# A change to a kernel

A Trainium2 kernel in raw Bass. Each change is traced through the code before it is run; then its result is given, and at the end why.

## The inputs

From the reference program:

~~~python
D_MODEL = 1024
BATCH = 1
SEQ = 512
DEPTH = 2
HEAD_DIM = 64
D_MIX = D_MODEL
DN_HEADS = 6
DN_WIDTH = DN_HEADS * HEAD_DIM
FX_HEADS = 6
FX_WIDTH = FX_HEADS * HEAD_DIM
POOL_GROUPS = 4
POOL_WIDTH = D_MIX - DN_WIDTH - FX_WIDTH
POOL_GROUP_DIM = POOL_WIDTH // POOL_GROUPS
POOL_WINDOWS = (2, 4, 8, 16)
CONV_WIDTH = 4
DN_CHUNK = 64
FX_BLOCK = 128
D_FF = 2816
N_EXPERTS = 8
TOP_K = 2
D_FF_EXPERT = 1536
N_DENSE = (DEPTH + 1) // 2
N_MOE = DEPTH // 2
EPS = 1e-6
N_IN = 4 * DN_WIDTH + 2 * DN_HEADS + 3 * FX_WIDTH + FX_HEADS + POOL_WIDTH
F32 = jnp.float32
DEPTH_2 = 1
CHUNK = 64
N_MEM = 256
A_HEADS = 8
A_HEAD_DIM = 64
A_WIDTH = A_HEADS * A_HEAD_DIM
DECAY_LORA = 64
AAA_LORA = 64
GATE_LORA = 128
LNX_EPS = 64e-5
B_BLOCKS = 8
B_WIDTH = 512
B_BLOCK_DIM = B_WIDTH // B_BLOCKS
B_CONV = 4
LRU_C = 8.0
X_HEADS = 4
X_HEAD_DIM = D_MODEL // X_HEADS
FFN_CONV = 3
NORM_EPS = 1e-6
RWKV_COLS = 3 * A_WIDTH + DECAY_LORA + AAA_LORA + GATE_LORA
_drawn_inputs = setup_inputs
def setup_inputs(seed=0):
    out = dict(first_inputs(seed))
    for name, value in second_inputs(seed + 1).items():
        if name != "x":
            out[name + "_2"] = value
    return out
def setup_inputs(seed=0):
    import zlib
    import numpy as np
    out = dict(_drawn_inputs(seed))
    spreads = {}
    factors = {'fx_qnorm': 3.849,
     'fx_knorm': 3.444,
     'b_in_2': 2.725,
     'k_k_2': 8.0,
     'k_a_2': 3.254,
     'lnx_g_2': 4.09,
     'lnx_b_2': 8.0,
     'conv_b_b_2': 3.892,
     'b_rg_a_2': 8.0,
     'b_rg_x_2': 8.0,
     'norm_x_g_2': 8.0,
     'norm_mem_g_2': 7.849,
     'ffn_conv_b_2': 33.618,
     'norm_ffn_g_2': 8.0}
    for name, (base, spread) in spreads.items():
        noise = np.random.default_rng([zlib.crc32(name.encode()), seed]).standard_normal(out[name].shape)
        drawn = base * np.exp(spread * noise) if base else spread * noise
        out[name] = __import__('jax').numpy.asarray(drawn.astype(out[name].dtype))
    for name, factor in factors.items():
        out[name] = (out[name] * factor).astype(out[name].dtype)
    return out
~~~

## The kernel

This version passes the check below. Parts that the changes do not touch are left out, as marked.

~~~python
import math
from contextlib import ExitStack
import concourse.bass as bass
from concourse import mybir
F32 = mybir.dt.float32
F32R = mybir.dt.float32r
ALU = mybir.AluOpType
ACT = mybir.ActivationFunctionType
AX = mybir.AxisListType
P = 128
T = 512
D = 1024
DT = D // P
TT = T // P
HD = 64
CH = 64
NCH = T // CH
# ... lines 18 to 30 left out
def turn_identity(m, pe, out, n):
    for _ in range(n):
        pe.transpose(out, m.ident[:, :], m.ident[:, :])
# ... lines 34 to 42 left out
    def sem(self, name):
        s = self.m.free_sems.pop() if self.m.free_sems else self.nc.alloc_semaphore(f"{name}_{self.what}_{len(self.sems)}")
        self.sems.append(s)
        return s
# ... lines 47 to 89 left out
def setup_phase(m, persist):
# ... lines 91 to 94 left out
    m.early = Early(m, EARLY_AT)
# ... lines 96 to 101 left out
    m.act_hi = persist.sb("act_hi", [P, DT, T], F32R)
    m.lo_at = -(-nc.sbuf_base // 32) * 32
    m.act_lo = persist.sb("act_lo", [P, DT, T], F32R)
    m.eps = persist.sb("eps", [P, 1])
    mask_buffers(m, persist)
    with Phase(m, "setup") as ph:
        stage = ph.sb("stage", [P, stages, P])
        xs = ph.sb("xs", [P, TT, D])
        ps = ph.banks()
# ... lines 111 to 115 left out
        for names, src, n, width, twice in rows:
            for v, name in enumerate(names):
                m.columns[name] = at + v * n
            done = 0
# ... lines 120 to 147 left out
        jobs = [(m.xT[:, k, :], k, T) for k in range(DT)] + [(m.params[:, s * P:(s + 1) * P], s, P) for s in range(stages)]
# ... lines 149 to 162 left out
        def _(dve):
            for n in range(0, len(jobs), 2):
                dst, bank, w = jobs[n]
# ... lines 166 to 168 left out
        def _(act):
# ... lines 170 to 172 left out
            for n in range(1, len(jobs), 2):
                dst, bank, w = jobs[n]
                act.wait_ge(turned, n + 1)
                act.activation(dst, ps[:, bank, 0:w], ACT.Copy).then_inc(copied_odd, 1)
# ... lines 177 to 179 left out
class Deferred:
    def __init__(self, m, ph, ps, x, gain, hi, lo, n=T, full=None, rstd=None, keep=None):
        self.m, self.x, self.gain, self.hi, self.lo, self.n = m, x, gain, hi, lo, n
        self.known = rstd is not None
        self.rstd = rstd if self.known else keep if keep is not None else ph.sb("rstd", [P, n])
        self.hi_done, self.done = ph.sem("x_rounded"), ph.sem("x_split")
        if not self.known:
            self.sq = full if full is not None else ph.sb("sq", [P, DT, n])
            self.sums = ps[:, 0, 0:n]
            self.squared, self.added, self.added_high, self.added_all, self.summed, self.root = (
                ph.sem(s) for s in ("squared", "added", "added_high", "added_all", "summed", "root"))
    def ready(self, t):
        return t + 1
# ... lines 193 to 200 stand in the diff
            for k in range(DT):
                act.activation(self.sq[:, k, :], self.x[:, k, :], ACT.Square).then_inc(self.squared, 1)
    def root_of_sums(self, act):
        if not self.known:
# ... lines 205 to 217 left out
            dve.wait_ge(self.added, DT // 2 - 1)
            dve.wait_ge(self.added_high, DT // 2 - 1)
            dve.tensor_tensor(self.sq[:, 0, :], self.sq[:, 0, :], self.sq[:, DT // 2, :], ALU.add).then_inc(self.added_all, 1)
    def sum_up(self, pe):
# ... lines 222 to 229 stand in the diff
    def rest_tiles(self, dve):
        if not self.known:
            high = DT // 2
            for n, k in enumerate(range(high + 1, DT)):
# ... lines 234 to 236 left out
                dve.tensor_tensor(self.sq[:, high, :], self.sq[:, high, :], self.sq[:, k, :], ALU.add).then_inc(self.added_high, 1)
    def root_ready(self, dve):
        if not self.known:
            dve.wait_ge(self.root, 2)
class Split:
    late = ()
    def __init__(self, ph, tiles, hi, lo):
        self.tiles, self.hi, self.lo = tiles, hi, lo
# ... lines 245 to 255 stand in the diff
        pass
    def rest_tiles(self, dve):
        pass
    def root_of_sums(self, act):
        pass
    def add_up(self, pool):
        pass
    def add_all(self, dve):
        pass
    def sum_up(self, pe):
        pass
    def root_ready(self, dve):
# ... lines 268 to 280 stand in the diff
            act.activation(self.hi[:, t, :], self.z[:, t, :], ACT.Copy).then_inc(self.rounded, 1)
    def rest_tiles(self, dve):
        dve.wait_ge(self.rooted, 1)
        for t in self.late:
            dve.tensor_tensor(self.z[:, t, :], self.z[:, t, :], self.logs[:, t, :], ALU.mult).then_inc(self.scaled, 1)
        for t in self.late:
            dve.wait_ge(self.rounded, t + 1)
            dve.tensor_tensor(self.lo[:, t, :], self.z[:, t, :], self.hi[:, t, :].bitcast(F32), ALU.subtract).then_inc(self.done, 1)
def norm_of(m, gain, hi=None, lo=None, full=None, rstd=None, keep=None):
    return lambda ph, ps: Deferred(m, ph, ps, m.xT, gain, m.act_hi if hi is None else hi, m.act_lo if lo is None else lo,
                                   full=full, rstd=rstd, keep=keep)
# ... lines 292 to 296 left out
class Early:
    def __init__(self, m, at):
        self.tile = m.nc.alloc_sbuf_tensor_at("early", [P, EARLY], F32, offset=at)
        self.landed, self.sent = m.nc.alloc_semaphore("early_landed"), 0
    def load(self, sp, sources):
        kt, width, at = sources[0].shape[1], sum(src.shape[2] for src in sources), 0
# ... lines 303 to 306 left out
    def view(self, kt, width):
        return self.tile[:, 0:kt * width].rearrange("p (k n) -> p k n", k=kt)
class Job:
    def __init__(self, groups, nf, load, hi, lo, dve, act=None, kt=DT, n=T, loads=(1, 1), after=None, tiles_a_group=1):
        self.groups, self.nf, self.load, self.hi, self.lo = groups, nf, load, hi, lo
        self.dve, self.act, self.kt, self.n, self.loads = dve, act, kt, n, loads
        self.after, self.tiles_a_group = after, tiles_a_group
        self.taken, self.base, self.begin, self.needs, self.by_rows = None, None, None, None, False
        self.heads = halves_of(nf)[0]
# ... lines 316 to 318 left out
    def view(self, buffer, q):
        if self.by_rows:
            size = self.heads * self.nf * P
            return buffer[:, q * size:(q + 1) * size].rearrange("p (k n) -> p k n", k=self.heads)
        tiles = self.half(q)
        return buffer[:, self.kt * P * tiles.start:self.kt * P * tiles.stop].rearrange("p (k n) -> p k n", k=self.kt)
# ... lines 325 to 340 left out
def dense_phase(m, make_jobs, what="dense", first=None, then=None, slot_size=SLOT):
    nc = m.nc
    with Phase(m, what) as ph:
        raw = [ph.sb(f"raw{s}", [P, slot_size]) for s in range(2)]
        w_hi = [ph.sb(f"w_hi{s}", [P, slot_size], F32R) for s in range(2)]
        w_lo = [ph.sb(f"w_lo{s}", [P, slot_size], F32R) for s in range(2)]
        ps = ph.banks()
# ... lines 348 to 353 stand in the diff
        early_landed = m.early.sent
        block = ph.enter_context(nc.Block())
        group0, land0 = [], []
        g = 0
        at = [[0, 0], [0, 0]]
        for job in jobs:
            group0.append(g)
            land0.append([list(x) for x in at])
# ... lines 362 to 371 left out
        def bank(j, k):
            return 4 * ((group0[j] + k) % 2)
        def is_early(j, i, k):
            return j == 0 and k == 0 and isinstance(i, int) and i == 0
        def raw_view(j, i, k, q):
            if q == 0 and is_early(j, i, k):
# ... lines 378 to 383 stand in the diff
                def body(i, k, j=j, job=job):
                    slot, unit, _ = place(j, i, k)
                    sp.wait_ge(split, unit * 2 + 2)
                    sources = job.load(i * 2 + k)
                    assert len(sources) == sum(job.loads)
                    for q in range(2):
                        first = 0
                        if q == 0 and is_early(j, i, k):
                            sp.nop().then_inc(landed[slot][q], 16)
                            continue
                        for src in sources[:job.loads[0]] if q == 0 else sources[job.loads[0]:]:
                            width = src.shape[2]
                            sp.dma_start(job.view(raw[slot], q)[:, :, first:first + width], src).then_inc(landed[slot][q], 16)
                            first += width
                over_groups(sp, job.groups, body, peel=j == 0 or job.begin is not None, middle=job.begin)
            if then:
                sp.wait_ge(split, 5)
                m.early.load(sp, then)
        if first:
            @block.gpsimd
            def _(pool):
                first.add_up(pool)
# ... lines 406 to 414 stand in the diff
            for j, job in enumerate(jobs):
                looped = (job.groups - 1) // 2
                peeled = bool(first) and j == 0 and looped > 0
                def pair(i, j=j, begins=False):
                    split_group(j, i, 1)
                    if begins:
                        after_second(eng)
                        if extra:
                            extra(eng, 0, -1)
                        split_group(j, i + 1, 0)
                        at_first(eng)
                    if extra and isinstance(i, int):
                        extra(eng, j, 2 * i)
                    empty(j, i, 0)
                    if not begins:
                        split_group(j, i + 1, 0)
                    if extra and isinstance(i, int):
                        extra(eng, j, 2 * i + 1)
                    empty(j, i, 1)
                if peeled:
                    pair(0, begins=True)
                if looped - peeled > 1:
                    with eng.Fori(int(peeled), looped) as i:
                        pair(i)
                elif looped - peeled:
                    pair(int(peeled))
                for g in range(2 * looped, job.groups):
                    if g + 1 < job.groups:
                        split_group(j, (g + 1) // 2, (g + 1) % 2)
                    elif j + 1 < len(jobs):
                        split_group(j + 1, 0, 0)
                    if first and j == 0 and g == 0:
                        after_second(eng)
                        at_first(eng)
                    if extra:
                        extra(eng, j, g)
                    empty(j, g // 2, g % 2)
        @block.scalar
        def _(act):
            def round_unit(j, i, k, halves=(0, 1)):
                slot, unit, land = place(j, i, k)
                act.wait_ge(full, unit + 1)
                for q in halves:
                    if q == 0 and is_early(j, i, k):
                        act.wait_ge(m.early.landed, early_landed)
                    act.wait_ge(landed[slot][q], land[q])
                    act.activation(jobs[j].view(w_hi[slot], q), raw_view(j, i, k, q), ACT.Copy).then_inc(rounded, 1)
            def empty(j, i, k):
# ... lines 463 to 469 stand in the diff
            dve.nop().then_inc(split, 4)
            dve.nop().then_inc(taken, 2)
            def rest_unit(j, i, k, halves=(0, 1)):
                slot, unit, _ = place(j, i, k)
                for q in halves:
                    dve.wait_ge(rounded, unit * 2 + (q + 1))
                    dve.tensor_tensor(jobs[j].view(w_lo[slot], q), raw_view(j, i, k, q), jobs[j].view(w_hi[slot], q).bitcast(F32),
                                      ALU.subtract).then_inc(split, 1)
            def empty(j, i, k):
# ... lines 479 to 489 stand in the diff
                    if aside and j == 0 and begins:
                        aside.tensor(pe, 0, 0, -1)
                    pe.wait_ge(taken, i * 2 + (group0[j] + k + 1))
                    slot, unit, _ = place(j, i, k)
                    for f in range(2 if job.by_rows else 0):
                        out = ps[:, bank(j, k) + f, 0:job.nf * P]
                        for t in range(job.kt):
                            q, at = t // job.heads, t % job.heads
                            if f == 0 and at == 0:
                                pe.wait_ge(split, unit * 2 + (q + 5))
                            hi, lo = (job.view(w[slot], q)[:, at, :] for w in (w_hi, w_lo))
                            x_hi, x_lo = (x[:, t, f * P:(f + 1) * P] for x in (job.hi, job.lo))
                            pe.matmul(out, x_hi, lo, start=t == 0, stop=False)
                            pe.matmul(out, x_lo, hi, start=False, stop=False)
                            last = pe.matmul(out, x_hi, hi, start=False, stop=t == job.kt - 1)
# ... lines 505 to 513 stand in the diff
                        out = ps[:, bank(j, k) + f, 0:job.n]
                        for t in tiles:
                            x_hi, x_lo = job.hi[:, t, :], job.lo[:, t, :]
                            if begins and f == 0:
                                if j == 0 and first and (not late or t in late):
                                    pe.wait_ge(first.done, first.ready(t))
                                if job.after is not None and t % job.tiles_a_group == 0:
                                    pe.wait_ge(taken, 2 + group0[job.after] + t // job.tiles_a_group + 1)
                            at = f - job.half(q).start
                            cols = slice(at * P, (at + 1) * P)
                            begin, end = t == passes[0][0], t == passes[-1][-1]
# ... lines 525 to 568 left out
def ffn_phase(m, then):
    gate, up, down = m.ins["ffn_gate"][0], m.ins["ffn_up"][0], m.ins["ffn_down"][0]
    half = 11
    def jobs(ph, ps, norm):
        buffers, jobs = swiglu_buffers(ph, half), []
# ... lines 574 to 581 left out
    m.before = persist.sb("before", [P, CH])
# ... lines 583 to 603 left out
    def keep(view, base, pattern, mult, op=ALU.is_ge, fill=0.0):
# ... lines 605 to 629 left out
def chunk_phase(m, r):
    nc = m.nc
    H, pairs = r.heads, r.heads // 2
    L = 6
    with Phase(m, "chunk") as ph:
# ... lines 635 to 637 left out
        ps = ph.banks()
# ... lines 639 to 676 left out
        def _(pe):
# ... lines 678 to 755 left out
            order = [(l, p) for l in range(1, L) for p in range(pairs)]
# ... lines 757 to 831 left out
        ps = ph.banks()
# ... lines 833 to 887 left out
def read_phase(m, r, then):
    nc = m.nc
    pairs = r.heads // 2
    with Phase(m, "read") as ph:
        ps = ph.banks()
        begun, full, kept = ph.sem("begun"), ph.sem("full"), ph.sem("kept")
# ... lines 894 to 931 left out
def turn_part(m, ph, ps, pairs, n=T, banks=8):
    nt = n // P
    tiles = [(src, dst, tile) for src, dst, k in pairs for tile in range(k)]
    turned, kept = ph.sem("turned"), ph.sem("kept")
    def tensor(pe):
        for k, (src, _, tile) in enumerate(tiles):
            if k >= banks:
                pe.wait_ge(kept, k - banks + 1)
            for t in range(nt):
                last = pe.transpose(ps[:, k % banks, t * P:(t + 1) * P], src[:, tile, t * P:(t + 1) * P], m.ident[:, :])
            last.then_inc(turned, 1)
# ... lines 943 to 958 left out
def plain_job(m, w, first, groups, nf, dst, hi=None, lo=None, **more):
    def load(g):
        return two_loads(k_major(w), g * (nf * P) + first, nf)
    def dve(eng, g, b, n):
        size = more.get("n", T)
        view, norm = more["ps"][:, b:b + nf, 0:size], more.get("norm")
# ... lines 965 to 967 left out
    return Job(groups, nf, load, hi if hi is not None else m.act_hi, lo if lo is not None else m.act_lo, dve, n=more.get("n", T))
def add_job(m, w, ps, nf=2):
# ... lines 970 to 978 left out
HALF = DT // 2
COLS = 3 * P
def woven_phase(m, what, make_groups, first, make_aside):
    nc = m.nc
    with Phase(m, what) as ph:
        raw = [m.early.view(HALF, COLS)] + [ph.sb(f"raw{s}", [P, HALF, COLS]) for s in range(1, 3)]
        w_hi = [ph.sb(f"w_hi{s}", [P, HALF, COLS], F32R) for s in range(2)]
        w_lo = [ph.sb(f"w_lo{s}", [P, HALF, COLS], F32R) for s in range(2)]
# ... lines 987 to 993 stand in the diff
        halves = [(g, k) for g in range(len(groups)) for k in range(2)]
        N = len(halves)
        bank = lambda g: 4 * (g % 2)
        early_landed = m.early.sent
        landed_by, total = [], [0, 0, 0]
        for h, (g, _) in enumerate(halves):
            total[h % 3] += 16 * len(groups[g].sources) if h else 0
            landed_by.append(total[h % 3])
        @block.sync
        def _(sp):
            aside.sync(sp)
            for h, (g, k) in enumerate(halves):
                if h == 0:
                    continue
                if h >= 3:
                    sp.wait_ge(split, h - 2)
                at = 0
                for src in groups[g].sources:
                    width = src.shape[2]
                    sp.dma_start(raw[h % 3][:, :, at:at + width], src[:, k * HALF:(k + 1) * HALF, :]).then_inc(landed[h % 3], 16)
                    at += width
                assert at == COLS
        @block.gpsimd
        def _(pool):
            norm.add_up(pool)
            aside.gpsimd(pool)
        @block.scalar
# ... lines 1021 to 1035 stand in the diff
                round_half(h + 2)
                if h == 0:
                    norm.root_of_sums(act)
                aside.scalar(act, h)
        @block.vector
        def _(dve):
            def rest_half(h):
                if h < N:
# ... lines 1044 to 1051 stand in the diff
            for h in range(N):
                rest_half(h + 2)
                g, k = halves[h]
                if g == 0 and k:
                    norm.root_ready(dve)
                if k:
                    dve.wait_ge(full, h + 1)
                    aside.start(dve, g)
                    groups[g].evict(dve, bank(g)).then_inc(taken, 1)
# ... lines 1061 to 1069 stand in the diff
                    for t in range(HALF):
                        x = k * HALF + t
                        if g == 0 and f == 0:
                            pe.wait_ge(norm.done, norm.ready(x))
                        hi, lo = (w[h % 2][:, t, f * P:(f + 1) * P] for w in (w_hi, w_lo))
                        pe.matmul(out, lo, m.act_hi[:, x, :], start=x == 0, stop=False)
                        pe.matmul(out, hi, m.act_lo[:, x, :], start=False, stop=False)
                        last = pe.matmul(out, hi, m.act_hi[:, x, :], start=False, stop=x == DT - 1)
                    if f == 2:
                        last.then_inc(full, 1)
# ... lines 1080 to 1083 left out
def dn_aside(m, ph, ps, taken, l, mix, s, r, fx):
# ... lines 1085 to 1092 left out
    small, late = fab[:, 1:4], fab[:, 3]
# ... lines 1094 to 1098 left out
        ph.sem(n) for n in ("tap", "conv", "silu", "squared", "summed", "logged", "rooted", "normed"))
    (fsquared, fsummed, flogged, frooted, fnormed) = (
        ph.sem(n) for n in ("fsquared", "fsummed", "flogged", "frooted", "fnormed"))
    g_act, g_dve, rows_done, spread, made, turned, kept = (
        ph.sem(n) for n in ("g_act", "g_dve", "rows_done", "spread", "made", "turned", "kept"))
    f_act, f_dve, gated = (ph.sem(n) for n in ("f_act", "f_dve", "gated"))
    masks_done = ph.sem("masks_done") if l == 0 else None
    consts, landed, pooled, p_full, p_kept = (ph.sem(n) for n in ("consts", "landed", "pooled", "p_full", "p_kept"))
# ... lines 1107 to 1158 left out
    def keep(act, n, dst, p, bank=7):
# ... lines 1160 to 1360 left out
    def turn(pe, src, p, bank=7):
# ... lines 1362 to 1431 left out
def forget_attention_part(m, ph, ps, r, fx, masked):
# ... lines 1433 to 1437 left out
        ph.sem(s) for s in ("v_turned", "v_kept", "even_copied", "even_own", "odd_own", "odd_keys"))
    scored, causal, topped, exped, inverse, normed, turned, kept, out_full, out_kept = (
        ph.sem(s) for s in ("scored", "causal", "topped", "exped", "inverse", "normed", "turned", "kept", "out_full", "out_kept"))
    low, high = slice(0, HD), slice(HD, P)
# ... lines 1442 to 1501 left out
    def tensor(pe, n):
        if n == -1:
            for p in range(3):
                if p >= 2:
                    pe.wait_ge(v_kept, p - 1)
                for t in range(TT):
                    last = pe.transpose(ps[:, 4 + p % 2, t * P:(t + 1) * P], v[:, p, t * P:(t + 1) * P], m.ident[:, :])
                last.then_inc(v_turned, 1)
        if n == 0:
            pe.wait_ge(v_kept, 3)
        if 0 <= n < PIECES:
            scores(pe, n)
        if 0 <= n - LAG < PIECES:
            turn_back(pe, n - LAG)
        if n >= LAG + TT and (n - LAG) % TT == 0:
            out_of(pe, (n - LAG) // TT - 1)
# ... lines 1518 to 1571 left out
def dn_core_phase(m, layer, r, fx, ready, then):
    nc = m.nc
    pairs, L = 3, 6
    with Phase(m, "core") as ph:
# ... lines 1576 to 1579 left out
        ps = ph.banks()
# ... lines 1581 to 1589 left out
        weighed, squared, summed, logged, rounded, split = (
# ... lines 1591 to 1609 left out
        order = [(l, p) for l in range(1, L) for p in range(pairs)]
# ... lines 1611 to 1907 left out
def mixer(m, l, then, route=None):
    w = m.ins["w_in"][l]
    with Phase(m, "mix") as mix:
# ... lines 1911 to 1917 left out
        r.heads, r.decayed = 6, True
# ... lines 1919 to 1922 left out
        with Phase(m, "dn") as s:
# ... lines 1924 to 1931 left out
            r.last = s.sb("last", [P, 3, NCH])
            def groups(ph, ps, norm):
                def trio(first, dst):
                    def evict(dve, b):
                        view = ps[:, b:b + 3, :]
# ... lines 1937 to 1969 left out
class Route:
    EARLY = 6
    GAIN = "norm2_1"
    def __init__(self, m):
        self.m = m
        self.h = m.nc.alloc_sbuf_tensor_at("route_h", [P, DT, T], F32, offset=ROUTE_AT)
        self.hi = m.nc.alloc_sbuf_tensor_at("route_hi", [P, DT, T], F32R, offset=ROUTE_AT + DT * T * 4)
        self.ring = m.nc.alloc_sbuf_tensor_at("route_sq", [P, 3, T], F32, offset=ROUTE_AT + 2 * DT * T * 4)
        self.squared, self.added, self.weighted, self.rounded, self.split = (
            m.nc.alloc_semaphore(f"route_{n}") for n in ("squared", "added", "weighted", "rounded", "split"))
    def place_rest(self, at):
        self.end = at + self.EARLY * T * 4
# ... lines 1982 to 2020 left out
def route_phase(m, route, x_tok, x_rows, place, lists, table, slots, spare, piece):
    nc = m.nc
    E, N = EXPERTS, ITEM_COLS
    assert ITEMS <= N
    with Phase(m, "route") as ph:
# ... lines 2026 to 2028 left out
        w_hi, w_lo = ph.sb("w_hi", [P, DT, E], F32R), ph.sb("w_lo", [P, DT, E], F32R)
# ... lines 2030 to 2040 left out
        tiles, more, begin, end = (ph.sb(n, [P, 1]) for n in ("tiles", "more", "begin", "end"))
        mine, shift, before = (ph.sb(n, [P, N]) for n in ("mine", "shift", "before"))
        RUN, PROB, NTH, ONE = (slice(32 * q, 32 * q + E) for q in range(4))
        DEEP = 3 * 32 + E
        ps = ph.banks()
        (consts, filled, parts, summed, root, full, by_expert_done, logits_full, centred, exped, turned, kept, stored) = (
            ph.sem(n) for n in ("consts", "filled", "parts", "summed", "root", "full", "by_expert_done", "logits_full", "centred", "exped",
                                "turned", "kept", "stored"))
# ... lines 2049 to 2052 left out
        RING = 5
# ... lines 2054 to 2139 left out
            pe.wait_ge(v_done, STEPS["tiles"])
# ... lines 2141 to 2211 left out
            assert n == STEPS["tiles"]
# ... lines 2213 to 2233 left out
def experts_phase(m, x_rows, y_rows, place, lists, table, slots, spare, piece, then):
    nc = m.nc
    PAIRS = 3
    A, B = 2 * PAIRS, 4
    U = A + B
    RING = 5
    assert 2 * U % RING == 0
    SLOT_A, SLOT_B = DT * BANK, 6 * BANK
# ... lines 2242 to 2248 left out
        raw = [ph.sb(f"raw{s}", [P, SLOT_A // 2]) for s in range(RING)]
        w_hi = [ph.sb(f"w_hi{s}", [P, SLOT_A], F32R) for s in range(2)]
        w_lo = [ph.sb(f"w_lo{s}", [P, SLOT_A], F32R) for s in range(2)]
# ... lines 2252 to 2261 left out
        ps = ph.banks()
        landed = [ph.sem(f"landed{s}") for s in range(RING)]
        (rounded, split, used, raw_used, picked, listed, list_kept, rows_asked, xg_turned, xg_rounded, xg_done, weighed, way_step, way_made,
         silu_done, h_done, h_turned, ht_rounded, ht_done, ho_done, y_kept_first, y_kept_second, y_asked, y_free, all_sent, tile_turned, tile_added) = (
            ph.sem(s) for s in ("rounded", "split", "used", "raw_used", "picked", "listed", "list_kept", "rows_asked", "xg_turned", "xg_rounded",
                                "xg_done", "weighed", "way_step", "way_made", "silu_done", "h_done", "h_turned", "ht_rounded", "ht_done", "ho_done",
                                "y_kept_first", "y_kept_second", "y_asked", "y_free", "all_sent", "tile_turned", "tile_added"))
# ... lines 2269 to 2352 left out
            def round_half(i, v, q):
                n = halves(v)
                ring = (2 * v + q) % RING
                act.wait_ge(landed[ring], landed_by(i, 2 * v + q))
                if q == 0:
                    act.wait_ge(used, i * U + (v + 1))
                s = slice(q * n, (q + 1) * n)
                act.activation(w_hi[v % 2][:, s], raw[ring][:, 0:n], ACT.Copy).then_inc(rounded, 1)
# ... lines 2361 to 2394 left out
            def rest_half(i, v, q):
                n = halves(v)
                s = slice(q * n, (q + 1) * n)
                dve.wait_ge(rounded, i * (2 * U) + (2 * v + q + 1))
                dve.tensor_tensor(w_lo[v % 2][:, s], raw[(2 * v + q) % RING][:, 0:n], w_hi[v % 2][:, s].bitcast(F32),
                                  ALU.subtract).then_inc(split, 1)
# ... lines 2401 to 2584 left out
class SideTiles:
    def __init__(self, m, gain, rstd, weights, rows, at):
        place = lambda name, shape, offset: m.nc.alloc_sbuf_tensor_at(m.name(name), shape, F32, offset=offset)
        self.m, self.gain, self.rstd, self.weights, self.rows = m, gain, rstd, weights, rows
        low, high = (place(f"side_h{q}", [P, DT // 2, T], (m.hi_at, m.lo_at)[q]) for q in range(2))
# ... lines 2590 to 2593 left out
        self.landed, self.stored = ([m.nc.alloc_semaphore(f"{n}{q}") for q in range(2)] for n in ("side_landed", "side_stored"))
        self.weighted, self.full, self.kept, self.scaled = (
            m.nc.alloc_semaphore(n) for n in ("side_weighted", "side_full", "side_kept", "side_scaled"))
# ... lines 2597 to 2606 left out
    def tensor(self, pe, ps, n, steps=range(DT)):
        for k in steps:
            if n == 0:
                pe.wait_ge(self.weighted, k + 1)
            if k == 0:
                pe.wait_ge(self.landed[n % 2], 16 * (n // 2 + 1))
                if n >= 2:
                    pe.wait_ge(self.kept, n - 1)
            last = pe.matmul(ps[:, 6 + n % 2, :], self.w[n % 2][:, k, :], self.h[k], start=k == 0, stop=k == DT - 1)
            if k == DT - 1:
                last.then_inc(self.full, 1)
# ... lines 2618 to 2622 left out
    def scale(self, pool, n):
        pool.wait_ge(self.kept, n + 1)
        pool.tensor_tensor(self.stage[n % 2][:, :], self.stage[n % 2][:, :], self.rstd[:, :], ALU.mult).then_inc(self.scaled, 1)
# ... lines 2626 to 2631 left out
    gelu, out, landed, conv, lam_a, lam_v, full, sig, v_done, a_done = (
        ph.sem(s) for s in ("gelu", "out", "landed", "conv", "lam_a", "lam_v", "full", "sig", "v_done", "a_done"))
# ... lines 2634 to 2637 left out
    bank = lambda n: n % 6
    def tensor(pe, n):
        j = n % N
        if n == 0:
            pe.wait_ge(landed, 32)
        pe.wait_ge(conv, 4 * (j + 1))
        if n >= 6:
            pe.wait_ge(sig, n - 5)
        w = wx if n >= N else wa
        pe.matmul(ps[0:HD, bank(n), :], w[0:HD, j, :], xb[0:HD, j, :], start=True, stop=True).then_inc(full, 1)
        pe.wait_ge(full, 2 * n + 1)
        pe.matmul(ps[HD:P, bank(n), :], w[HD:P, j, :], xb[HD:P, j, :], start=True, stop=True).then_inc(full, 1)
# ... lines 2650 to 2739 left out
        ps = ph.banks()
# ... lines 2741 to 2782 left out
        self.landed = m.nc.alloc_semaphore("lora_landed")
# ... lines 2784 to 2791 left out
        wa, wg, landed = lora.wa, lora.wg, lora.landed
        ps = ph.banks()
        full, kept, scaled = (ph.sem(s) for s in ("full", "kept", "scaled"))
# ... lines 2795 to 2827 left out
        ps = ph.banks()
# ... lines 2829 to 2893 left out
    scanned, before, a_done, v_done = (ph.sem(s) for s in ("scanned", "before", "a_done", "v_done"))
# ... lines 2895 to 2928 left out
        ps = ph.banks()
        scale = rw_scale_part(m, ph, rw, ld, kk, b, bd, kd, r.last)
        turned, kept = ph.sem("turned"), ph.sem("kept")
        block = ph.enter_context(m.nc.Block())
        tiles = [(v, r.v_tok, j, 0) for j in range(N)] + [(kk, r.a_tok, j, 3) for j in range(N)]
# ... lines 2934 to 2966 left out
ASIDE_BANKS = (2, 3, 6, 7)
# ... lines 2968 to 2970 left out
    (summed, centred, squared, logged, rooted, normed, shifted, gated, rounded, lo_done, weighed, eps_done) = (
        ph.sem(f"out_{s}") for s in ("summed", "centred", "squared", "logged", "rooted", "normed", "shifted", "gated", "rounded",
                                     "lo_done", "weighed", "eps_done"))
    mem_landed, mem_squared, mem_logged, mem_rooted, mem_scaled, mem_turned, mem_rounded, mem_done = (
        ph.sem(f"mem_{s}") for s in ("landed", "squared", "logged", "rooted", "scaled", "turned", "rounded", "done"))
    bank = lambda j: ps[:, ASIDE_BANKS[j], :]
# ... lines 2977 to 2984 left out
    def tensor(pe, job, group, f):
        if (job, group, f) == (0, 0, -1):
            for j in range(N):
                pe.matmul(bank(j), m.pair_ones[:, :], y[:, j, :], start=True, stop=True).then_inc(summed, 1)
        if (job, group, f) == (0, 0, 1):
            for j in range(N):
                pe.wait_ge(squared, j + 1)
                pe.matmul(bank(j), m.pair_ones[:, :], sq[:, j, :], start=True, stop=True).then_inc(summed, 1)
        if (job, group, f) == (3, 1, 1):
            for k in range(DT):
                for t in range(2):
                    if k == 0:
                        pe.wait_ge(mem_scaled, t + 1)
                    last = pe.transpose(mem_bank(k)[:, t * P:(t + 1) * P], rows[:, t, k * P:(k + 1) * P], m.ident[:, :])
                if k % 2:
                    last.then_inc(mem_turned, 1)
# ... lines 3001 to 3063 left out
    part.load_memory, part.lo_done, part.tiles = load_memory, lo_done, N
# ... lines 3065 to 3070 left out
        view = ps[:, b:b + nf, :]
# ... lines 3072 to 3078 left out
    job = Job(groups, nf, load, m.act_hi, m.act_lo, dve, act)
# ... lines 3080 to 3118 left out
            r.last = s.sb("last", [P, 4, NCH])
# ... lines 3120 to 3211 left out
        ps = ph.banks()
# ... lines 3213 to 3311 left out
    job = Job(D // (NF * P), NF, load, x_hi, x_lo, dve)
# ... lines 3313 to 3368 left out
class LastNorm:
    def __init__(self, m, gain):
# ... lines 3371 to 3373 left out
        self.squared, self.weighted, self.added = (m.nc.alloc_semaphore(f"last_{n}") for n in ("squared", "weighted", "added"))
# ... lines 3375 to 3482 left out
~~~

## The check

Each version is built for the chip and then run in the instruction-level simulator with its race detector on. The run must end, and the outputs must be finite and agree with the reference within bounds. A version can fail by a data race, a semaphore race, a deadlock, NaN or inf, wrong values, a read of memory that it has not written, or a refusal by the build. The simulator fills memory that was never written with NaN and refuses most reads of bytes that still belong to an earlier tile.

## Change 1, to the kernel above

~~~diff
--- before.py
+++ after.py
@@ -193,8 +193,14 @@
     late = ()
     def times(self, ap, nf):
         return self.rstd[:, :].unsqueeze(1).to_broadcast([P, nf, self.n])
-    def roots(self, act):
+    order = tuple(range(DT))
+    weights_before = {1: 0, 2: 1}
+    def rounded_tile(self, pe, t):
+        pe.wait_ge(self.hi_done, t + 1)
+    def roots(self, act, weights):
         for k in range(DT):
+            if k in self.weights_before:
+                weights(act, self.weights_before[k])
             act.activation(self.hi[:, k, :], self.x[:, k, :], ACT.Copy, scale=col(self.m, self.gain, k)).then_inc(self.hi_done, 1)
     def round_tiles(self, act):
         if not self.known:
@@ -222,8 +228,10 @@
         if not self.known:
             pe.wait_ge(self.added_all, 1)
             pe.matmul(self.sums, self.m.ones[:, :], self.sq[:, 0, :], start=True, stop=True).then_inc(self.summed, 1)
-    def scale(self, dve):
+    def scale(self, dve, weights):
         for k in range(DT):
+            if k in self.weights_before:
+                weights(dve, self.weights_before[k])
             dve.wait_ge(self.hi_done, k + 1)
             dve.scalar_tensor_tensor(out=self.lo[:, k, :], in0=self.x[:, k, :], scalar=col(self.m, self.gain, k),
                                      in1=self.hi[:, k, :].bitcast(F32), op0=ALU.mult, op1=ALU.subtract).then_inc(self.done, 1)
@@ -245,11 +253,19 @@
         self.rounded, self.done = ph.sem("y_rounded"), ph.sem("y_done")
     def ready(self, t):
         return t + 1
-    def roots(self, act):
+    order = tuple(range(DT))
+    weights_before = {1: 0, 2: 1}
+    def rounded_tile(self, pe, t):
+        pe.wait_ge(self.rounded, t + 1)
+    def roots(self, act, weights):
         for t, y in enumerate(self.tiles):
+            if t in self.weights_before:
+                weights(act, self.weights_before[t])
             act.activation(self.hi[:, t, :], y, ACT.Copy).then_inc(self.rounded, 1)
-    def scale(self, dve):
+    def scale(self, dve, weights):
         for t, y in enumerate(self.tiles):
+            if t in self.weights_before:
+                weights(dve, self.weights_before[t])
             dve.wait_ge(self.rounded, t + 1)
             dve.tensor_tensor(self.lo[:, t, :], y, self.hi[:, t, :].bitcast(F32), ALU.subtract).then_inc(self.done, 1)
     def round_tiles(self, act):
@@ -268,13 +284,17 @@
         pass
 class LateSplit(Split):
     late = (0, 1, 2)
+    order = (4, 5, 6, 7, 3)
     def __init__(self, ph, z, logs, hi, lo):
         self.z, self.logs, self.hi, self.lo = z, logs, hi, lo
         self.rooted, self.scaled, self.rounded, self.done = (ph.sem(f"z_{n}") for n in ("rooted", "scaled", "rounded", "done"))
-    def roots(self, act):
+    def roots(self, act, weights):
+        weights(act, 0)
+        weights(act, 1)
         act.activation(self.logs, self.logs, ACT.Exp, scale=-0.5).then_inc(self.rooted, 1)
-    def scale(self, dve):
-        pass
+    def scale(self, dve, weights):
+        weights(dve, 0)
+        weights(dve, 1)
     def round_tiles(self, act):
         for t in self.late:
             act.wait_ge(self.scaled, t + 1)
@@ -348,6 +368,8 @@
         landed = [[ph.sem(f"landed{s}{q}") for q in range(2)] for s in range(2)]
         first = first and first(ph, ps[:, 7:8])
         rounded, split, full, taken = (ph.sem(s) for s in ("rounded", "split", "full", "taken"))
+        if first:
+            part_rounded, part_split = ph.sem("part_rounded"), ph.sem("part_split")
         jobs = make_jobs(ph, ps, first)
         jobs, aside = jobs if isinstance(jobs, tuple) else (jobs, None)
         assert all(job.kt * job.nf * P <= slot_size for job in jobs)
@@ -378,6 +400,12 @@
                 return m.early.view(jobs[0].kt, jobs[0].heads * P)
             return jobs[j].view(raw[(group0[j] + k) % 2], q)
         assert jobs[0].loads[0] == 1
+        half_kt = jobs[0].kt // 2
+        parts = [range(0, half_kt), range(half_kt, jobs[0].kt)]
+        if first:
+            parts = parts if first.order[0] in parts[0] else parts[::-1]
+        def part_of(view, n):
+            return view[:, parts[n].start:parts[n].stop, :]
         @block.sync
         def _(sp):
             for j, job in enumerate(jobs):
@@ -406,9 +434,10 @@
                 if aside:
                     aside.gpsimd(pool)
         def walk(eng, split_group, empty, before, then, at_first, after_second, extra):
-            split_group(0, 0, 0, (0,))
             if first:
                 before(eng)
+            else:
+                split_group(0, 0, 0, (0,))
             split_group(0, 0, 0, (1,))
             if first:
                 then(eng)
@@ -463,7 +492,15 @@
                 if jobs[j].act:
                     act.wait_ge(full, i * 2 + (group0[j] + k + 3))
                     jobs[j].act(act, i * 2 + k, bank(j, k), i * 2 + (k + 1))
-            walk(act, round_unit, empty, first and first.roots, first and first.round_tiles, first and first.root_of_sums,
+            def round_part(act, n):
+                if n == 0:
+                    act.wait_ge(m.early.landed, early_landed)
+                act.activation(part_of(jobs[0].view(w_hi[0], 0), n), part_of(raw_view(0, 0, 0, 0), n), ACT.Copy
+                               ).then_inc(rounded if n else part_rounded, 1)
+            def opening(act):
+                act.wait_ge(full, 1)
+                first.roots(act, round_part)
+            walk(act, round_unit, empty, opening, first and first.round_tiles, first and first.root_of_sums,
                  lambda act: None, aside and aside.scalar)
         @block.vector
         def _(dve):
@@ -479,11 +516,62 @@
                 dve.wait_ge(full, i * 2 + (group0[j] + k + 3))
                 dve.wait_ge(taken, i * 2 + (group0[j] + k + 2))
                 jobs[j].dve(dve, i * 2 + k, bank(j, k), i * 2 + (k + 1)).then_inc(taken, 1)
-            walk(dve, rest_unit, empty, first and first.scale, first and first.rest_tiles, first and first.root_ready,
+            def rest_part(dve, n):
+                dve.wait_ge(rounded if n else part_rounded, 1)
+                dve.tensor_tensor(part_of(jobs[0].view(w_lo[0], 0), n), part_of(raw_view(0, 0, 0, 0), n),
+                                  part_of(jobs[0].view(w_hi[0], 0), n).bitcast(F32), ALU.subtract).then_inc(split if n else part_split, 1)
+            def opening(dve):
+                first.scale(dve, rest_part)
+            walk(dve, rest_unit, empty, opening, first and first.rest_tiles, first and first.root_ready,
                  first and first.add_all, aside and aside.vector)
         @block.tensor
         def _(pe):
+            def open_tile(out, job, order):
+                hi, lo = job.view(w_hi[0], 0), job.view(w_lo[0], 0)
+                def product(w, x, t, begin=False, end=False):
+                    return pe.matmul(out, w[:, t, 0:P], x[:, t, :], start=begin, stop=end)
+                def high(n):
+                    t = order[n]
+                    pe.wait_ge(part_rounded if t in parts[0] else rounded, 1)
+                    if t not in first.late and not first.late:
+                        first.rounded_tile(pe, t)
+                    product(hi, job.hi, t, begin=n == 0)
+                def low_weight(n):
+                    t = order[n]
+                    if t in parts[0]:
+                        pe.wait_ge(part_split, 1)
+                    else:
+                        pe.wait_ge(split, 5)
+                    return product(lo, job.hi, t)
+                def low_tile(n):
+                    t = order[n]
+                    if not first.late:
+                        pe.wait_ge(first.done, first.ready(t))
+                    return product(hi, job.lo, t, end=n == len(order) - 1 and not first.late)
+                high(0)
+                if first.late:
+                    for n in range(1, len(order)):
+                        high(n)
+                        low_tile(n - 1)
+                    low_tile(len(order) - 1)
+                    for n in range(len(order)):
+                        last = low_weight(n)
+                    return last
+                low_tile(0)
+                high(1)
+                low_weight(0)
+                low_weight(1)
+                low_tile(1)
+                high(2)
+                for n in range(2, len(order)):
+                    if n + 1 < len(order):
+                        high(n + 1)
+                    low_weight(n)
+                    last = low_tile(n)
+                return last
             pe.nop().then_inc(full, 2)
+            if first:
+                turn_identity(m, pe, ps[:, bank(0, 0), 0:P], 8)
             for j, job in enumerate(jobs):
                 def body(i, k, j=j, job=job):
                     begins = k == 0 and isinstance(i, int) and i == 0
@@ -505,9 +593,17 @@
                         if f:
                             last.then_inc(full, 1)
                     late = first.late if begins and j == 0 and first else ()
-                    passes = [] if job.by_rows else [[t for t in range(job.kt) if t not in late]] + ([late] if late else [])
+                    opens = begins and j == 0 and first
+                    ready = list(first.order) if opens else [t for t in range(job.kt)]
+                    passes = [] if job.by_rows else [ready] + ([late] if late else [])
                     for tiles, f in [(tiles, f) for tiles in passes for f in range(job.nf)]:
                         q = int(f >= job.heads)
+                        if opens and f == 0 and tiles is passes[0]:
+                            assert job.heads == 1 and job.after is None
+                            last = open_tile(ps[:, bank(j, k), 0:job.n], job, ready)
+                            if aside:
+                                aside.tensor(pe, 0, 0, 0)
+                            continue
                         if f in (0, job.heads) and tiles is passes[0]:
                             pe.wait_ge(split, unit * 2 + (q + 5))
                         hi, lo = job.view(w_hi[slot], q), job.view(w_lo[slot], q)
@@ -987,7 +1083,10 @@
         ps = ph.banks()
         landed = [ph.sem(f"landed{s}") for s in range(3)]
         norm = first(ph, ps[:, 7:8])
+        norm.weights_before = {1: 0, 4: 1}
         rounded, split, full, taken = (ph.sem(s) for s in ("rounded", "split", "full", "taken"))
+        part_rounded, part_split = ph.sem("part_rounded"), ph.sem("part_split")
+        parts = [slice(0, P), slice(P, COLS)]
         groups = make_groups(ph, ps, norm)
         aside = make_aside(ph, ps, taken)
         block = ph.enter_context(nc.Block())
@@ -1021,15 +1120,15 @@
         def _(act):
             def round_half(h):
                 if h < N:
-                    if h:
-                        act.wait_ge(landed[h % 3], landed_by[h])
-                    else:
-                        act.wait_ge(m.early.landed, early_landed)
+                    act.wait_ge(landed[h % 3], landed_by[h])
                     if h >= 2:
                         act.wait_ge(full, h - 1)
                     act.activation(w_hi[h % 2][:, :, :], raw[h % 3][:, :, :], ACT.Copy).then_inc(rounded, 1)
-            round_half(0)
-            norm.roots(act)
+            def round_part(act, n):
+                if n == 0:
+                    act.wait_ge(m.early.landed, early_landed)
+                act.activation(w_hi[0][:, :, parts[n]], raw[0][:, :, parts[n]], ACT.Copy).then_inc(rounded if n else part_rounded, 1)
+            norm.roots(act, round_part)
             round_half(1)
             norm.round_tiles(act)
             for h in range(N):
@@ -1044,8 +1143,11 @@
                     dve.wait_ge(rounded, h + 1)
                     dve.tensor_tensor(w_lo[h % 2][:, :, :], raw[h % 3][:, :, :], w_hi[h % 2][:, :, :].bitcast(F32),
                                       ALU.subtract).then_inc(split, 1)
-            rest_half(0)
-            norm.scale(dve)
+            def rest_part(dve, n):
+                dve.wait_ge(rounded if n else part_rounded, 1)
+                dve.tensor_tensor(w_lo[0][:, :, parts[n]], raw[0][:, :, parts[n]], w_hi[0][:, :, parts[n]].bitcast(F32),
+                                  ALU.subtract).then_inc(split if n else part_split, 1)
+            norm.scale(dve, rest_part)
             rest_half(1)
             norm.rest_tiles(dve)
             norm.add_all(dve)
@@ -1061,9 +1163,48 @@
                 aside.vector(dve, h)
         @block.tensor
         def _(pe):
+            turn_identity(m, pe, ps[:, bank(0), 0:P], 8)
+            def open_half():
+                def product(f, w, x, t, begin=False):
+                    pe.matmul(ps[:, bank(0) + f, :], w[0][:, t, f * P:(f + 1) * P], x[:, t, :], start=begin, stop=False)
+                def high(t):
+                    norm.rounded_tile(pe, t)
+                    product(0, w_hi, m.act_hi, t, begin=t == 0)
+                def low_tile(t):
+                    pe.wait_ge(norm.done, norm.ready(t))
+                    product(0, w_hi, m.act_lo, t)
+                pe.wait_ge(part_rounded, 1)
+                high(0)
+                low_tile(0)
+                high(1)
+                pe.wait_ge(part_split, 1)
+                product(0, w_lo, m.act_hi, 0)
+                product(0, w_lo, m.act_hi, 1)
+                low_tile(1)
+                high(2)
+                high(3)
+                product(0, w_lo, m.act_hi, 2)
+                low_tile(2)
+                product(0, w_lo, m.act_hi, 3)
+                low_tile(3)
+                pe.wait_ge(rounded, 1)
+                for f in (1, 2):
+                    for t in range(HALF):
+                        product(f, w_hi, m.act_hi, t, begin=t == 0)
+                        product(f, w_hi, m.act_lo, t)
+                pe.wait_ge(split, 1)
+                for f in (1, 2):
+                    for t in range(HALF):
+                        product(f, w_lo, m.act_hi, t)
             for h, (g, k) in enumerate(halves):
                 if k == 0 and g >= 2:
                     pe.wait_ge(taken, g - 1)
+                if h == 0:
+                    open_half()
+                    pe.nop().then_inc(full, 1)
+                    for f in range(3):
+                        aside.tensor(pe, h, f)
+                    continue
                 pe.wait_ge(split, h + 1)
                 for f in range(3):
                     out = ps[:, bank(g) + f, :]
~~~

### Trace

1. Hunks in order.
 - `Deferred` and `Split` gain `order`, `weights_before` and `rounded_tile`. `roots` and `scale` call a `weights` callback between activation tiles.
 - `LateSplit` gets `order = (4,5,6,7,3)` and calls both weight parts first.
 - `dense_phase`: new semaphores `part_rounded` and `part_split`. The first weight unit, half 0, is divided along k into two `parts`.
 - `walk` runs `before` in place of `split_group(0,0,0,(0,))`.
 - ACT gets `round_part` and `opening`; DVE gets `rest_part` and `opening`.
 - PE gets `open_tile`, eight identity transposes into bank 0, and a new first pass.
 - `woven_phase`: the same two semaphores, with column `parts` 0:128 and 128:384. Half 0 goes through `open_half`, then `pe.nop().then_inc(full, 1)`, then three `aside.tensor` calls.

2. Dense counts on ACT and DVE. Part 0 raises `part_rounded` to 1 and part 1 raises `rounded` to 1. The later `split_group(0,0,0,(1,))` raises `rounded` to 2. DVE's q=1 waits `rounded` at 0*2+2 = 2, which matches. `split` starts at 4, part 1 makes it 5 and q=1 makes it 6. PE waits 5 and then 6. The SP wait `split` 5 before the next early load follows part 1's subtraction; part 0's is earlier on the strict FIFO DVE queue. These totals are unchanged.

3. Removed waits in dense. `round_unit` waited `full` >= 1, and the new `opening` has `act.wait_ge(full, 1)`. It also waited `m.early.landed`, kept at n == 0; part 1 follows on the same engine. The wait `landed[0][0]` >= 16 came only from `sp.nop()`, so it carried no data. A later unit in slot 0 waits for the higher total, which needs its own DMA. Nothing is lost here.

4. Could the dense opening deadlock? For `Deferred` and `Split`, ACT does tile 0, part 0, tile 1, part 1, tile 2 and onward. DVE does lo 0, part 0, lo 1, part 1, lo 2. PE needs part 0 and tile 0, then `done` 1, `hi_done` 2, `part_split` 1, `done` 2 and `hi_done` 3. A middle trip n=4 takes tile 5 high, then `split` 5, then `done` 5. The last trip n=7 needs `done` 8. ACT and DVE never wait on these PE products, so no cycle arises.

5. `LateSplit`: `half_kt` is 4 for kt=8 and order[0]=4 is outside range(0,4), so parts reverse to 4..7 and 0..3. Highs of 4..7 need `part_rounded`; tile 3 needs `rounded`. `low_weight(4)` takes tile 3 and waits `split` 5, which also covers weights 0..2 for the late pass. The start flag is on tile 4, no stop is set in `open_tile`, and the late pass ends the group. Each tile gets its three products.

6. `order = range(DT)` is eight tiles while `job.kt` might be smaller. `ready = list(first.order)` would then overrun. The constructions of `Split` jobs are left out, so nothing is concluded. Heads equal to 1 is asserted. The full increment at the end of a unit is in left-out lines; the f=0 pass only skips its own iteration.

7. Warm-up transposes write fp32 identity to 128 columns of bank 0, before any real product there. The group's first matmul has `start=True`, which clears the bits and overwrites. Both writes are on PE, whose matmuls go in program order. `sums` is in bank 7. No conflict is seen in the printed banks.

8. Woven products. For f=0: highs 0..3, lo-tiles 0..3 and lo-weights 0..3 give 12. For f=1 and 2: 8 products after `rounded` 1 and 4 after `split` 1, also 12 each. Each f has its own bank, with start at t=0. Half 1 continues with x=4..7 and stops at 7. The order of additions differs only at rounding level. `weights_before = {1: 0, 4: 1}`: ACT reaches part 1 after tile 3 and PE needs only tiles 0..3 before `rounded` 1, so there is no cycle. DVE's `rest_half(1)` waits `rounded` 2, given by `round_half(1)`.

9. Woven release of slot 0. Before, half 0 fell through to `if f == 2: last.then_inc(full, 1)`, attached to a matmul. Now it is `open_half()` followed by `pe.nop().then_inc(full, 1)`. The reader of that count is `round_half(2)`: `if h >= 2: act.wait_ge(full, h - 1)`, that is 1, then a write of all of `w_hi[0]`. DVE's `rest_half(2)` waits `rounded` 3 and writes `w_lo[0]`, so it rests on the same count.

10. Does the nop order the matmuls before that wait? The Trainium skill's PSUM page states that a nop is a sequencer instruction: earlier instructions need only be dispatched, so its increment can fire with a matmul in flight. It asks for the increment on the producing matmul, or on a drain. PE's queue is 64 deep. `open_half` ends with eight matmuls reading `w_lo[0]`, preceded by eight pairs reading `w_hi[0]` for f=1 and 2. All can be queued when the nop runs.

11. Does another wait close this? ACT does tiles 4..7, `round_half(1)` and `round_tiles` before `round_half(2)`. Those take time but wait on no later PE event; `landed[2]` is a DMA, issued without any PE wait. DVE's `rest_half(2)` needs only ACT. `sq`'s sum is signalled by `summed`, but the PE `sum_up` call is not in the printed lines and ACT waits for the root only after `round_half(2)`. No printed line orders PE's last reads of `w_hi[0]` or `w_lo[0]` before these writes.

12. The existing `pe.nop().then_inc(full, 2)` in dense precedes all matmuls, so it claims no completion. The new nop is different: it stands for the end of 36 matmuls. The count itself agrees (1 after half 0, 2 after half 1).

13. `aside.tensor(pe, 0, f)` now runs after the release rather than between columns. The aside bodies are left out, but `full` is signalled earlier relative to them, so ACT's progress is not held back.

14. Weighing: the dense opening holds in printed lines. The woven release through a nop leaves `w_hi[0]` and `w_lo[0]` open to overwriting under PE reads, which a race detector would report without needing bad timing. The remaining doubt is whether the checker treats the PE nop as completing in order after the matmuls. The forecast is a data race in `woven_phase`.

Verdict before the run: it fails with a data race (chance of passing: 30 in 100).

### Result

The version failed with a data race.

~~~text
RaceCondition: Single-core race (core 0)
WRITE(proj_5_3_w_hi0) without proper synchronization with prior op READ(proj_5_3_w_hi0) which is PE instruction #45, but this WRITE is only synchronized with PE instructions through #35.
Prior Instruction I-903 :  PE Matmult wait:S[x_split_proj_5_4]>=1 out=[dt.float32@proj_5_psum_set:[[4096, 128], [1, 512]]] in=[dt.float32r@keep_1_7_act_lo_set:[[4096, 128], [1, 512]], dt.float32r@proj_5_3_w_hi0_set:[[1536, 128], [1, 128]]] start_tensor_calc=False stop_tensor_calc=False tile_size=(128, 128) tile_position=(0, 0) 
Current Instruction I-462 : ACT Activation wait:S[full_proj_5_13]>=1 out=[dt.float32r@proj_5_3_w_hi0_set:[[1536, 128], [1, 1536]]] in=[dt.float32@proj_5_2_raw2_set:[[1536, 128], [1, 1536]], 0, 1, 0] func=ActivationFunctionType.Copy  update:S[rounded_proj_5_11]++1
~~~

## Trying a fix

Steps 9 and 10 found it: I-462 is `round_half(2)` released by `full` at 1, and I-903, PE #45, is `low_tile(0)`, past the covered #35. The repair must attach that increment to the last matmul of `open_half`; no other printed nop signals finished work.

~~~diff
--- before.py
+++ after.py
@@ -1167,5 +1167,5 @@
             def open_half():
                 def product(f, w, x, t, begin=False):
-                    pe.matmul(ps[:, bank(0) + f, :], w[0][:, t, f * P:(f + 1) * P], x[:, t, :], start=begin, stop=False)
+                    return pe.matmul(ps[:, bank(0) + f, :], w[0][:, t, f * P:(f + 1) * P], x[:, t, :], start=begin, stop=False)
                 def high(t):
                     norm.rounded_tile(pe, t)
@@ -1196,11 +1196,11 @@
                 for f in (1, 2):
                     for t in range(HALF):
-                        product(f, w_lo, m.act_hi, t)
+                        last = product(f, w_lo, m.act_hi, t)
+                return last
             for h, (g, k) in enumerate(halves):
                 if k == 0 and g >= 2:
                     pe.wait_ge(taken, g - 1)
                 if h == 0:
-                    open_half()
-                    pe.nop().then_inc(full, 1)
+                    open_half().then_inc(full, 1)
                     for f in range(3):
                         aside.tensor(pe, h, f)
~~~

The last `w_lo` product now raises `full` when it completes, and matmuls complete in program order, so all 36 reads of slot 0 precede the writes behind `full` at 1. The count stays 1 and then 2. The remaining risk is a second fault: the new `continue` skips left-out lines after the column loop body, and `order` assumes eight tiles in `Split`. Passing looks likely. Chance of passing: 85 in 100.

The patched version passed the check.

The run confirms that attaching the increment to the last `w_lo` product clears the race and that no second fault stops the check; the patched version was not run on a chip. The patch cures the fault and keeps the change whole; slot 0 is now released once its reads are complete, still before the `aside.tensor` calls. The word "must" before the run was too strict: a PE drain after the products could also have carried the increment. The forecast's "skips left-out lines" was a guess at left-out lines. The dense hunks were not tested alone.

## Why change 1 failed

The deciding rule is from the Trainium skill's PSUM page: an increment attached to an engine instruction fires on its completion, while a nop's waits only for earlier instructions to be dispatched. Before the change, `last.then_inc(full, 1)` on the f == 2 matmul protected half 0.

A chip is exposed too, since the weights may be overwritten while a matmul still reads them. Corruption there was not run.

The trace in hindsight. The forecast was right, by the right cause. Steps 9 and 10 decided it and hold. The result settles the doubt in step 14: the detector does not credit the PE nop with completion of the matmuls before it. The reported pair is an early `w_hi[0]` read in the f = 0 products; steps 9 to 11 dwell on the last reads, but the same missing order covers it. Step 6 rested on unseen `Split` constructions and step 13 on unseen aside bodies; the patched version passed with both unchanged.

To carry over. When the release of a matmul's operand buffers moves, check that the increment that frees them still sits on the last matmul that reads them, on a later matmul, on a PE drain after it, or behind such a drain or a wait that covers that matmul, because an increment on a trailing PE nop with no such wait or drain before it does not show that those reads are complete.
